# A change to a kernel

A Trainium2 kernel in raw Bass. Each change is traced through the code before it is run; then its result is given, and at the end why.

## The inputs

From the reference program:

~~~python
D_MODEL = 1024
BATCH = 1
SEQ = 512
DEPTH = 1
N_MEM = 256
CONV_CH = D_MODEL
CONV_WIDTH = 31
N_HEADS = 8
HEAD_DIM = D_MODEL // N_HEADS
ATTN_W = N_HEADS * HEAD_DIM
IDX_HEADS = 8
IDX_DIM = 64
TOPK_MAX = 256
Q_BLOCK = 128
X_HEADS = 4
X_HEAD_DIM = 128
X_W = X_HEADS * X_HEAD_DIM
D_FF = 4 * D_MODEL
EPS = 1e-6
IN_SIZES = (CONV_CH, CONV_CH, ATTN_W, ATTN_W, ATTN_W, IDX_HEADS * IDX_DIM, IDX_DIM, IDX_HEADS, D_MODEL, D_MODEL)
IN_WIDTH = sum(IN_SIZES)
ML_HEADS = 4
ML_QK = 64
ML_V = 128
ML_CONV = 4
ML_CHUNK = 64
MLA_HEADS = 8
MLA_NOPE = 64
MLA_ROPE = 32
MLA_V = 64
MLA_Q_RANK = 256
MLA_KV_RANK = 128
ROPE_THETA = 10000.0
D_FF_2 = 4 * D_MODEL
ML_WIDTH = ML_HEADS * ML_V
MLA_WIDTH = MLA_HEADS * MLA_V
MIX_WIDTH = ML_WIDTH + MLA_WIDTH
QK_COLS = 2 * ML_HEADS * ML_QK
GATE_COLS = 2 * ML_HEADS
IN_WIDTH_2 = QK_COLS + 2 * ML_WIDTH + GATE_COLS + MLA_Q_RANK + MLA_KV_RANK + MLA_ROPE
_drawn_inputs = setup_inputs
def setup_inputs(seed=0):
    out = dict(first_inputs(seed))
    for name, value in second_inputs(seed + 1).items():
        if name != "x":
            out[name + "_2"] = value
    return out
def setup_inputs(seed=0):
    import zlib
    import numpy as np
    out = dict(_drawn_inputs(seed))
    spreads = {}
    factors = {'norm_mix_g': 3.359,
     'b_gate': 8.0,
     'conv_ln_g': 5.128,
     'conv_ln_b': 5.342,
     'norm_x_g': 8.0,
     'norm_mem_g': 8.0,
     'conv_b_2': 15.195,
     'q_norm_2': 7.379,
     'kv_norm_2': 2.695,
     'norm_ffn_g': 4.187,
     'ml_head_norm_2': 7.511}
    for name, (base, spread) in spreads.items():
        noise = np.random.default_rng([zlib.crc32(name.encode()), seed]).standard_normal(out[name].shape)
        drawn = base * np.exp(spread * noise) if base else spread * noise
        out[name] = jnp.asarray(drawn.astype(out[name].dtype))
    for name, factor in factors.items():
        out[name] = (out[name] * factor).astype(out[name].dtype)
    return out
~~~

## The kernel

This version passes the check below. Parts that the changes do not touch are left out, as marked.

~~~python
from contextlib import ExitStack
import numpy as np
import concourse.bass as bass
from concourse import mybir
ALU = mybir.AluOpType
ACT = mybir.ActivationFunctionType
AX = mybir.AxisListType
F32 = mybir.dt.float32
F32R = mybir.dt.float32r
I32 = mybir.dt.int32
P = 128
D = 1024
KB = D // P
T = 512
TB = T // P
M = 256
MB = M // P
EPS = 1e-6
TAPS = 31
PAD = TAPS - 1
HEADS = 8
# ... lines 22 to 24 left out
XH = 4
# ... lines 26 to 34 left out
RING = 4
AHEAD = 3
X_FILLED = (0, 2, 3, 5, 6, 7, 8, 9)
POOL_ADDS = (0, 2, 4)
# ... lines 39 to 45 stand in the diff
_n = 0
for _name, _count in STAGES:
# ... lines 48 to 54 stand in the diff
_n = 0
for _name, _count in OUTS:
    O[_name] = _n
# ... lines 58 to 64 left out
COL = {}
_n = 0
for _name, _count in COLS:
    COL[_name] = _n
    _n += _count
NCOLS = _n
# ... lines 71 to 76 left out
NCONST = _n
# ... lines 78 to 85 left out
angles centred cn_hi_done cn_ready cn_scaled conv_done convact_ready cq_squared f_hi f_ready f_sq
floors_done gains_ready gate_step gated gates_done gates_turned gcols_done hg_hi hg_ready ki_split
kr_moved kv_keys_done kv_odd kv_values_done late_landed ln_added ln_hi ln_inv ln_root ln_scaled ln_silu ln_squared
# ... lines 89 to 95 stand in the diff
uq_out vm_rows wi_copied wi_turned x2_done x2_gained y_pool y_scaled y_written rows_done
"""
# ... lines 98 to 102 left out
BESIDE_BANK = 7
CONV_AT = {0: 0, 1: 2, 5: 1, 8: 3}
# ... lines 105 to 111 stand in the diff
        def sem(name):
            return ctx.enter_context(nc.semaphore(name))
        def at(name, shape, offset, dt=F32):
            return nc.alloc_sbuf_tensor_at(name, shape, dt, offset=offset)
        W0, A0, B0, C0 = 2048, 34816, 67584, 101376
        G0, H0, QK0, BIAS0, KX0, TMP0, CON0 = 134144, 166912, 183296, 191488, 199680, 207872, 220160
        w_hi = at("w_hi", [P, RING, 1024], W0, F32R)
        w_raw = at("w_raw", [P, RING, 1024], W0 + 16384)
        w_lo = at("w_lo", [P, RING, 1024], W0 + 16384, F32R)
        a_hi = at("a_hi", [P, KB, T], A0, F32R)
        a_lo = at("a_lo", [P, KB, T], A0 + 16384, F32R)
# ... lines 123 to 126 left out
        conv_in = at("conv_in", [P, KB, PAD + T], B0)
        conv_io = at("conv_io", [P, KB, T], B0 + 17408)
        gate_c = at("gate_c", [P, KB, T], G0)
        gate_a = at("gate_a", [P, KB, T], G0 + 16384)
        res = at("res", [P, KB, T], H0)
        values = at("values", [P, TB, D], H0)
# ... lines 133 to 137 left out
        bias = at("bias", [P, TB, T], BIAS0)
        kxT = at("kxT", [P, XH, M], KX0)
        vx = at("vx", [P, MB, XH * P], KX0 + 4096)
        probs = at("probs", [P, 2, T], TMP0 + 4096)
        probsT = at("probsT", [P, 2, T], TMP0 + 8192)
        cols = at("cols", [P, NCOLS], CON0)
        consts = at("consts", [P, NCONST], CON0 + 1792)
# ... lines 145 to 153 left out
        gcols = at("gcols", [P, 2, TB, ML_HEADS], small0 + 2528)
        fcols = at("fcols", [P, TB, ML_HEADS], small0 + 2656)
# ... lines 156 to 167 stand in the diff
        wi_rows = at("wi_rows", [P, T], C0 + 26624)
        relu = at("relu", [P, 2, T], TMP0)
        score = bias
# ... lines 171 to 214 left out
        def col(name, i=0, n=1, p0=0, p1=P):
            return cols[p0:p1, COL[name] + i:COL[name] + i + n]
# ... lines 217 to 221 left out
        ps = [ctx.enter_context(nc.psum_tensor(f"bank{i}", [P, 512], F32)) for i in range(8)]
        STAT = 4
        raw_landed = [sem(f"raw_landed{i}") for i in range(RING)]
        w_hi_done = sem("w_hi_done")
        w_lo_done = sem("w_lo_done")
# ... lines 227 to 235 stand in the diff
        block = ctx.enter_context(nc.Block())
        def w_slot(t, slot, k, n=P):
            return t[:, slot, k * n:(k + 1) * n]
        DSA_G, X_G, MLA_G = 0, HEADS, HEADS + XH
# ... lines 240 to 261 left out
            return ps[6 + U % 2] if U < 4 * MLA_G else ps[6]
        def wo_bank(j):
# ... lines 264 to 274 stand in the diff
                    sp.dma_start(w_raw[:, j, :],
                                 stream[bass.ds(RING * i + j, 1), :, :].rearrange("o p n -> (o p) n")
                                 ).then_inc(raw_landed[j], 16)
            for i in range(KB):
                if i in POOL_ADDS:
                    sp.wait_ge(sems["y_pool"], POOL_ADDS.index(i) + 1)
                else:
                    sp.wait_ge(sems["y_written"], len([j for j in range(i + 1) if j not in POOL_ADDS]))
                sp.dma_start(out[:, i, :], y_out[:, i, :]).then_inc(out_landed, 16)
            sp.wait_ge(out_landed, 16 * KB)
        @block.gpsimd
        def _(pool):
            nc.gpsimd.memset(conv_in[:, :, 0:PAD], 0.0).then_inc(sems["pad_zeroed"], 1)
            def remainder(c, j):
                pool.wait_ge(w_hi_done, c + 1)
                nc.gpsimd.tensor_tensor(w_lo[:, j, :], w_raw[:, j, :], w_hi[:, j, :].bitcast(F32),
# ... lines 291 to 297 stand in the diff
                remainder(c, c % RING)
            pool.wait_ge(sems["rstd_ready"], 8)
            for j in range(KB):
                nc.gpsimd.tensor_tensor(res[:, j, :], res[:, j, :], col("norm_final_g", j).to_broadcast([P, T]),
                                        ALU.mult).then_inc(sems["x2_gained"], 1)
            for j in range(KB):
                pool.wait_ge(sems["x2_gained"], j + 1)
                nc.gpsimd.tensor_tensor(res[:, j, :], res[:, j, :], rstd[:, :], ALU.mult).then_inc(sems["x2_done"], 1)
# ... lines 306 to 323 left out
                pool.wait_ge(sems["post_scaled"], j + 1)
                pool.wait_ge(sems["x2_done"], KB)
                nc.gpsimd.tensor_tensor(res[:, j, :], res[:, j, :], mixed[:, j, :], ALU.add
                                        ).then_inc(sems["post_added"], 1)
# ... lines 328 to 336 left out
        def _(pe):
            def mm(o, l, r, start=True, stop=True):
                return nc.tensor.matmul(o, l, r, start=start, stop=stop)
# ... lines 340 to 343 left out
            def bank_free(o, first=None):
                if (o if first is None else first) >= DVE_FROM + RING:
                    pe.wait_ge(evac_dve, o - RING + 1 - DVE_FROM)
                elif first is not None or RING <= o <= DVE_FROM:
                    pe.wait_ge(evac_act, o - RING + 1)
            def chunk(c, slot, o, bank, hi, lo, width=T, ready=None, base=0, first=None, ks=range(KB)):
                if ks[0] == 0:
                    pe.wait_ge(w_lo_done, c + 1)
                    if o is not None:
                        bank_free(o, first)
                for k in ks:
                    if ready is not None:
                        pe.wait_ge(ready, base + k + 1)
                    m = three(ps[bank][:, 0:width], w_slot(w_hi, slot, k), w_slot(w_lo, slot, k),
                              hi[:, k, 0:width], lo[:, k, 0:width], k == 0, k == KB - 1)
                if ks[-1] == KB - 1:
                    m.then_inc(chunk_done, 1)
# ... lines 361 to 371 left out
            def token_major(c0, o0, blocks, hi, lo, ready=None, base=0, beside=None):
                for t in range(RING):
                    slot = (c0 + t) % RING
                    if beside is not None:
                        beside(t)
                    pe.wait_ge(w_lo_done, c0 + t + 1)
                    for b in range(blocks):
                        if t == 0:
                            bank_free(o0 + b)
                        for kk in range(2):
                            k = 2 * t + kk
                            if ready is not None and b == 0:
                                pe.wait_ge(ready, base + k + 1)
                            o = ps[(o0 + b) % RING][:, :]
                            xh, xl = hi[:, k, b * P:(b + 1) * P], lo[:, k, b * P:(b + 1) * P]
                            wh, wl = w_slot(w_hi, slot, kk, T), w_slot(w_lo, slot, kk, T)
                            mm(o, xh, wh, k == 0, False)
                            mm(o, xh, wl, False, False)
                            m = mm(o, xl, wh, False, k == KB - 1)
                        if t == RING - 1 and b < blocks - 1:
                            m.then_inc(sems["rows_done"], 1)
                    m.then_inc(chunk_done, 1)
# ... lines 394 to 399 left out
            def token_scales(squares, src, n, part=None, last=None):
                if part in (None, 0):
                    pe.wait_ge(*squares)
                    if last is not None:
                        pe.wait_ge(*last[0])
                    for tb in range(TB):
                        b = slice(tb * P, (tb + 1) * P)
                        m = mm(ps[STAT][:, tb:tb + 1], src[:, b], ones[:, 0:1], True, last is None)
                        if last is not None:
                            m = mm(ps[STAT][:, tb:tb + 1], last[1][:, b], ones[:, 0:1], False, True)
                    m.then_inc(sems["stat_ready"], 1)
                if part in (None, 1):
                    pe.wait_ge(sems["spread_done"], n)
                    for tb in range(TB):
                        m = mm(ps[5][:, tb * P:(tb + 1) * P], ones, spread[:, tb, :])
                    m.then_inc(sems["scales_ready"], 1)
            def attend(G0, n_heads, score, value, hook=None):
# ... lines 417 to 420 left out
                        pe.wait_ge(sems["p_ready"], U - 1)
# ... lines 422 to 424 left out
                    pe.wait_ge(sems["p_scaled"], U + 1)
# ... lines 426 to 431 left out
                def values_out(n):
                    U, G, qb = 4 * G0 + n, G0 + n // 4, n % 4
                    pe.wait_ge(sems["pT_copied"], U + 1)
                    if qb == 0 and G > 0:
                        pe.wait_ge(sems["o_ready"], G)
                    nk = keys_of(G, qb) // P
                    for kb in range(nk):
                        m = mm(out_of(G)[0][:, qb * P:(qb + 1) * P], value(G, kb),
                               probsT[:, U % 2, kb * P:(kb + 1) * P], kb == 0, kb == nk - 1)
                    m.then_inc(sems["pv_done"], 1)
                scores(0)
                scores(1)
                for n in range(n_units):
# ... lines 445 to 447 left out
                        hook(n)
                    turn(n)
# ... lines 450 to 460 stand in the diff
            pe.wait_ge(sems["mem_added"], 3)
            mm(ps[4][:, 0:M], ones, mem_sq[:, 0, :])
            for b in range(MB):
                m = mm(ps[4][:, M + b:M + b + 1], mem_sq[:, 0, b * P:(b + 1) * P], ones[:, 0:1])
            m.then_inc(sems["stat_ready"], 1)
            pe.wait_ge(evac_act, O["KI"] + 1)
            pe.wait_ge(sems["stat_root"], 1)
            for tb in range(TB):
                m = nc.tensor.transpose(ps[5][:, tb * IDX_HEADS:(tb + 1) * IDX_HEADS],
# ... lines 470 to 475 stand in the diff
                if n >= 2:
                    pe.wait_ge(sems["relu_ready"], n - 1)
                o, keys, b = ps[6 + n % 2][:, 0:(qb + 1) * P], slice(0, (qb + 1) * P), slice(qb * P, (qb + 1) * P)
                if n == 0:
                    pe.wait_ge(sems["qi_split"], IDX_HEADS)
# ... lines 481 to 490 stand in the diff
                    pe.wait_ge(evac_act, o - 1 if n >= 2 else O["ATT"])
                chunk(c, c % RING, None, n % 2, a_hi, a_lo, ks=ks)
            def conv_out_chunk(j, ks=range(KB)):
                c = CH["CO"] + j
                if ks[0] == 0 and j < 2:
                    pe.wait_ge(evac_act, DVE_FROM)
                elif ks[0] == 0:
                    pe.wait_ge(evac_dve, j - 1)
                chunk(c, c % RING, None, j % 2, b_hi, b_lo, ready=sems["convact_ready"] if j == 0 else None, ks=ks)
            def dsa_score(G, qb, o):
                pe.wait_ge(evac_act, O["ATT"] + 2 * G + 2)
                return mm(o, qT[:, G % 2, qb * P:(qb + 1) * P], kT[:, G % 2, 0:(qb + 1) * P])
            def dsa_hook(n):
                near = range(LN_SILU_AT - 1, LN_SILU_AT + 2)
                for u in (near if n == LN_SILU_AT else [] if n in near else [n]):
                    filler, ks = (u - 2) // 2, range(4 * (u % 2), 4 * (u % 2) + 4)
                    if 0 <= filler < 2 * (HEADS - 2):
                        qk_chunk(4 + filler, ks)
                    elif filler >= 0:
                        conv_out_chunk(filler - 2 * (HEADS - 2), ks)
                if n in (LN_MEAN_AT, LN_VAR_AT):
                    pe.wait_ge(sems["ln_added"], (KB - 1) * (1 if n == LN_MEAN_AT else 2))
# ... lines 513 to 519 stand in the diff
                conv_out_chunk(j)
            pe.wait_ge(sems["ln_root"], 1)
            pe.wait_ge(evac_dve, KB)
            stage("AO", KB, c_hi, c_lo, ready=sems["o_ready"])
            stage("MX", KB, a_hi, a_lo, ready=sems["mix_ready"])
            def xq_chunk(h, ks=range(KB)):
# ... lines 526 to 528 left out
                chunk(CH["QX"] + h, (CH["QX"] + h) % RING, None, (3, 0, 1, 3)[h], b_hi, b_lo,
                      ready=sems["hg_ready"] if h == 0 else None, ks=ks)
# ... lines 531 to 654 left out
            def beside(n):
                for u in range(sum(BESIDE[:n]), sum(BESIDE[:n + 1])):
                    if u < TB * KB:
                        values_step(u // KB, u % KB)
                    else:
                        gate_step(u // KB - TB, u % KB)
            pe.wait_ge(evac_dve, O["OA"] - DVE_FROM)
            pe.wait_ge(sems["rstd_ready"], 8)
# ... lines 663 to 717 left out
                    pe.wait_ge(sems["q_roped"], h + 1)
# ... lines 719 to 751 left out
                mm(ps[STAT][:, :], ones, sq[:, k % 2, :], k == 0, k == KB - 1).then_inc(sems["post_summed"], 1)
            feed_forward("FF2", 1, 3, norm_pre_mlp)
            pe.wait_ge(sems["rstd_ready"], 10)
            token_scales((sems["ssq_added"], 5 * KB - 2), ssq, 3, last=((sems["res_sq"], 6 * KB), sq[:, (KB - 1) % 2, :]))
        @block.scalar
        def _(act):
# ... lines 758 to 764 left out
            def round_to(c):
                while rounded[0] <= min(c + AHEAD, CHUNKS - 1):
                    n = rounded[0]
                    round_chunk(n, n % RING, n // RING + 1)
                    rounded[0] += 1
            def root(n, dst, bank, scale, width=T, sums=None):
                if sums is None:
                    act.wait_ge(sems["stat_ready"], n + 1 if n < 9 else n)
                else:
                    act.wait_ge(*sums)
                A.activation(dst, ps[bank][:, 0:width], ACT.Sqrt, bias=eps, scale=scale).then_inc(sems["stat_root"], 1)
            def empty(c, o, dst, rows=slice(0, P), width=T, row_block=None):
                if row_block is None:
                    act.wait_ge(chunk_done, c + 1)
                else:
                    act.wait_ge(sems["rows_done"], row_block + 1)
                A.copy(dst, ps[o % RING][rows, 0:width]).then_inc(evac_act, 1)
            def attend(G0, n_heads, hook=None, after=None):
                n_units = 4 * n_heads
                def exps(n):
# ... lines 785 to 789 left out
                    A.activation(probs[:, U % 2, r], ps[4 + U % 2][:, r], ACT.Exp, bias=negmax[:, U % 2:U % 2 + 1],
                                 scale=-1.0, accum_out=rowsum[:, U % 2:U % 2 + 1]).then_inc(sems["p_ready"], 1)
# ... lines 792 to 795 left out
                        act.wait_ge(sems["pv_done"], U - 1)
                    r = slice(0, keys_of(G, qb))
                    A.copy(probsT[:, U % 2, r], turned_bank(U)[:, r]).then_inc(sems["pT_copied"], 1)
                def out_hi(G):
                    o, hi, _ = out_of(G)
                    act.wait_ge(sems["pv_done"], 4 * (G + 1))
                    if G == MLA_G + MLA_HEADS - 2:
                        act.wait_ge(chunk_done, CH["WO"])
                    A.copy(hi, o).then_inc(sems["o_hi"], 1)
                exps(0)
                exps(1)
                for n in range(n_units):
# ... lines 808 to 812 left out
                    if n % 4 == 0 and n >= 4:
                        out_hi(G0 + n // 4 - 1)
# ... lines 815 to 849 stand in the diff
                act.wait_ge(chunk_done, CH["QI"] + j + 1)
                bank = ps[(O["QI"] + j) % RING]
                A.copy(qi_parts[low, 2 * j, :], bank[low, :])
                A.copy(qi_parts[high, 2 * j + 1, :], bank[high, :]).then_inc(evac_act, 1)
            round_to(CH["KI"])
            act.wait_ge(chunk_done, CH["KI"] + 1)
# ... lines 856 to 858 left out
            A.mul(wi_rows[0:IDX_HEADS, :], bank[IDX_DIM:IDX_DIM + IDX_HEADS, :],
                  float(IDX_HEADS) ** -0.5).then_inc(evac_act, 1)
            for n in range(3 * IDX_HEADS):
                qb = 1 + n // IDX_HEADS
                act.wait_ge(sems["logits_ready"], n + 1)
                if n >= 2:
# ... lines 865 to 872 stand in the diff
                act.wait_ge(chunk_done, c + 1)
                if j % 2 == 0:
# ... lines 875 to 892 stand in the diff
                act.wait_ge(chunk_done, c + 1)
                dst = (qT if n % 2 == 0 else kT)[:, (n // 2) % 2, :]
                A.copy(dst, ps[n % 2][:, :]).then_inc(evac_act, 1)
            def dsa_hook(n):
# ... lines 897 to 903 left out
                if LN_MEAN_AT < n <= LN_MEAN_AT + KB // 2:
                    for k in range(2 * (n - LN_MEAN_AT) - 2, 2 * (n - LN_MEAN_AT)):
                        act.wait_ge(sems["centred"], k + 1)
                        A.activation(ln_sq[:, k, :], conv_io[:, k, :], ACT.Square).then_inc(sems["ln_squared"], 1)
# ... lines 908 to 923 left out
            act.wait_ge(sems["pv_done"], 4 * X_G)
# ... lines 925 to 937 left out
                    act.wait_ge(sems["post_summed"], i - 1)
                elif e == 5 and i < 2:
                    act.wait_ge(sems["post_summed"], KB - 1 + i)
# ... lines 941 to 989 left out
            act.wait_ge(sems["pv_done"], 4 * MLA_G)
# ... lines 991 to 1040 left out
                A.copy(qh[0:NOPE, 4 * t + 1, :], ps[(o + 2) % RING][NOPE:2 * NOPE, :]).then_inc(sems["q_moved"], 1)
                act.wait_ge(chunk_done, c + 1)
                A.copy(qh[0:NOPE, 4 * t + 3, :], ps[(o + 3) % RING][NOPE:2 * NOPE, :]).then_inc(sems["q_moved"], 1)
# ... lines 1044 to 1050 left out
                    A.copy(qh[rr, 4 * t + i, :], qrot[ROPE * i:ROPE * (i + 1), t, :]).then_inc(sems["q_roped"], 1)
# ... lines 1052 to 1055 left out
            def ml_step(h, st):
# ... lines 1057 to 1061 left out
                if 2 <= st < 2 + TB:
# ... lines 1063 to 1069 left out
                    if jb < TB - 1:
                        m = A.activation(decay[:, u % 2, P:T - jb * P], mrow[:, (jb + 1) * P:T], ACT.Exp,
                                         bias=g, scale=-1.0)
# ... lines 1073 to 1114 left out
                         (sems["post_added"], j) if j else (sems["post_first"], 1))
            root(9, rstd[:, :], STAT, 1.0 / D, sums=(sems["post_summed"], KB))
# ... lines 1117 to 1120 left out
        def _(dve):
# ... lines 1122 to 1126 left out
                V.reciprocal(t, t).then_inc(sems["rstd_ready"], 1)
                dve.wait_ge(sems["rstd_ready"], n + 1)
# ... lines 1129 to 1132 left out
            def token_scales(n, count):
                inverse(n, ncol[:, :])
                spread_columns(ncol, spread, sems["spread_done"])
                dve.wait_ge(sems["scales_ready"], count)
# ... lines 1137 to 1140 left out
            def attend(G0, n_heads, hook=None):
# ... lines 1142 to 1147 left out
                        dve.wait_ge(sems["p_ready"], U - 1)
# ... lines 1149 to 1152 left out
                def normalise(n):
                    U, G, qb = 4 * G0 + n, G0 + n // 4, n % 4
                    b = U % 2
                    dve.wait_ge(sems["p_ready"], U + 1)
# ... lines 1157 to 1159 left out
                    V.tensor_scalar(p, p, rowinv[:, b:b + 1], None, ALU.mult).then_inc(sems["p_scaled"], 1)
                mask(0)
                mask(1)
                for n in range(n_units):
# ... lines 1164 to 1168 left out
                    if n % 4 == 0 and n >= 4:
                        out_lo(G0 + n // 4 - 1)
# ... lines 1171 to 1198 stand in the diff
                bank = ps_of(O["QI"] + j)
                for n, (own, other) in enumerate(((low, high), (high, low))):
                    if j < 4:
                        V.tensor_tensor(qi_parts[other, 2 * j + n, :], bank[own, :],
                                        qi_parts[own, 2 * j + n, :].bitcast(F32), ALU.subtract
                                        ).then_inc(sems["qi_split"], 1)
# ... lines 1205 to 1208 left out
            V.tensor_tensor(mem_sq[:, :, :], mem_raw[:, :, :], mem_raw[:, :, :], ALU.mult).then_inc(sems["mem_squared"], 1)
# ... lines 1210 to 1233 left out
                V.tensor_tensor(s, s, con("bias", P, T - P), ALU.add).then_inc(sems["score_masked"], 1)
# ... lines 1235 to 1248 left out
            for b in range(1, TB):
                s = score[:, b, 0:(b + 1) * P]
# ... lines 1251 to 1271 stand in the diff
                        last = k == TAPS - 1
                        V.scalar_tensor_tensor(out=blk(conv_io, e, 0, T) if last else acc, in0=u, scalar=w,
                                               in1=acc, op0=ALU.mult, op1=ALU.add
                                               ).then_inc(sems["conv_done"] if last else sems["tap_done"], 1)
            def gate_conv(j):
                dve.wait_ge(chunk_done, CH["CO"] + j + 1)
                V.tensor_tensor(gate_c[:, j, :], ps[j % 2][:, :], gate_c[:, j, :], ALU.mult).then_inc(evac_dve, 1)
            def dsa_hook(n):
                beside = (n - 2) // 2 - 2 * (HEADS - 2)
# ... lines 1281 to 1284 left out
                if n == MEM_SCALE_AT + 1:
                    for h in range(XH):
                        V.tensor_tensor(kxT[:, h, :], kxT[:, h, :], mem_rstd[:, 0:M], ALU.mult
                                        ).then_inc(sems["mem_scaled"], 1)
                if n == MEM_SCALE_AT + 2:
# ... lines 1290 to 1300 stand in the diff
                    dve.wait_ge(sems["ln_sum"], 1)
                    for k in range(2 * (n - LN_MEAN_AT), 2 * (n - LN_MEAN_AT) + 2):
                        V.scalar_tensor_tensor(out=conv_io[:, k, :], in0=ps[3][:, :], scalar=-1.0 / D,
                                               in1=conv_io[:, k, :], op0=ALU.mult, op1=ALU.add
                                               ).then_inc(sems["centred"], 1)
                if LN_MEAN_AT < n <= LN_MEAN_AT + KB // 2:
                    for k in range(max(2 * (n - LN_MEAN_AT) - 2, 1), 2 * (n - LN_MEAN_AT)):
# ... lines 1308 to 1310 left out
                        V.tensor_tensor(ln_rstd[:, :], ln_sq[:, 0, :] if k == 1 else ln_rstd[:, :],
                                        ln_sq[:, k, :], ALU.add).then_inc(sems["ln_added"], 1)
                if n in (LN_VAR_AT + 1, LN_VAR_AT + 2):
                    dve.wait_ge(sems["ln_root"], 1)
                    half = ln_rstd[:, (n - LN_VAR_AT - 1) * (T // 2):(n - LN_VAR_AT) * (T // 2)]
                    V.reciprocal(half, half).then_inc(sems["ln_inv"], 1)
# ... lines 1317 to 1471 left out
            V.memset(qk_in[:, :, 0:ML_TAPS - 1], 0.0).then_inc(sems["qk_pad"], 1)
            dve.wait_ge(sems["qk_pad"], 1)
# ... lines 1474 to 1531 left out
                    dve.wait_ge(sems["q_moved"], 2 * t + i + 1)
# ... lines 1533 to 1639 left out
                                       in1=ps[5][:, :], op0=ALU.mult, op1=ALU.mult).then_inc(sems["post_scaled"], 1)
                if j == 0:
                    dve.wait_ge(sems["x2_done"], KB)
                    dve.wait_ge(sems["post_scaled"], 1)
                    V.tensor_tensor(res[:, 0, :], res[:, 0, :], mixed[:, 0, :], ALU.add).then_inc(sems["post_first"], 1)
# ... lines 1645 to 1666 left out
def _stream(i):
    w1, w2 = i["w_in"][0], i["w_in_2"][0]
    kv, chunks = i["wx_kv"][0], []
    def blocks(w, n, c0=0):
        chunks.extend(_block(w, slice(c0 + P * j, c0 + P * (j + 1))) for j in range(n))
    def rows(w, c0):
        chunks.extend(_block(w[2 * P * t:2 * P * (t + 1)], slice(c0, c0 + T)) for t in range(4))
    ca, cg, q0, k0, v0 = 0, D, 2 * D, 3 * D, 4 * D
    qi0 = 5 * D
# ... lines 1676 to 1693 stand in the diff
    blocks(i["w_conv_out"][0], KB)
    blocks(i["w_attn_out"][0], KB)
    blocks(i["w_mix_out"][0], KB)
# ... lines 1697 to 1788 left out
~~~

## The check

Each version is built for the chip and then run in the instruction-level simulator with its race detector on. The run must end, and the outputs must be finite and agree with the reference within bounds. A version can fail by a data race, a semaphore race, a deadlock, NaN or inf, wrong values, a read of memory that it has not written, or a refusal by the build. The simulator fills memory that was never written with NaN and refuses most reads of bytes that still belong to an earlier tile.

## Change 1, to the kernel above

~~~diff
--- before.py
+++ after.py
@@ -39,7 +39,7 @@
 MASKED = -3.0e38
 TAKEN = -3.4e38
 TAKEN_BELOW = -3.2e38
-STAGES = [("MK", 4), ("MV", 4), ("QI", 4), ("KI", 1), ("C", 16), ("G", 16), ("V", 8), ("ATT", 16),
+STAGES = [("V", 8), ("QI", 4), ("KI", 1), ("MK", 4), ("MV", 4), ("C", 16), ("G", 16), ("ATT", 16),
           ("CO", 8), ("AO", 8), ("MX", 8), ("QX", 4), ("OX", 4), ("FF1", 64), ("CQ", 2), ("CKV", 1),
           ("KR", 1), ("QK", 4), ("UQ", 2), ("UKV", 1), ("OA", 1), ("VM", 4), ("OM", 3), ("WO", 8), ("FF2", 64)]
 CH = {}
@@ -48,7 +48,7 @@
     CH[_name] = _n
     _n += _count
 CHUNKS = _n
-OUTS = [("MK", 4), ("MV", 2), ("QI", 4), ("KI", 1), ("C", 16), ("G", 16), ("V", 8), ("ATT", 16),
+OUTS = [("V", 8), ("QI", 4), ("KI", 1), ("MK", 4), ("MV", 2), ("C", 16), ("G", 16), ("ATT", 16),
         ("CO", 8), ("AO", 8), ("MX", 8), ("QX", 4), ("OX", 8), ("FF1", 64), ("CQ", 2), ("CKV", 1),
         ("KR", 1), ("QK", 4), ("UQ", 8), ("UKV", 8), ("OA", 1), ("VM", 4), ("OM", 3), ("WO", 8), ("FF2", 64)]
 O = {}
@@ -89,7 +89,7 @@
 ln_sum logits_ready mean2 mem_added mem_scaled mem_squared mix_added mix_hi mix_ready ml_conv ml_decay
 ml_den ml_diag ml_floor ml_gated ml_hi ml_inv ml_mrow ml_num ml_out ml_ready ml_root ml_rows ml_s ml_sT
 ml_scale ml_spread ml_sq ml_sum ml_var norm2 o_gated o_hi o_ready ox_first pT_copied pT_ready p_inv
-p_ready p_scaled pad_zeroed post_added post_first post_scaled post_summed pv_done q_moved q_roped qi_split qk_pad
+p_ready p_scaled pad_zeroed pool_added pool_gated post_added post_first post_scaled post_summed products pv_done q_moved q_roped qi_split qk_pad
 qk_silu relu_ready res_sq res_sqg rope_done rope_q rope_step row_step rstd_ready rt_cols rt_done
 rt_turned s_masked s_ready scales_ready score_added score_masked sines spread_done squares squares_added
 ssq_added ssqg_added start_hi start_ready start_scaled stat_ready stat_root tap_done topk_done topk_step
@@ -105,7 +105,13 @@
 SILU_AT = {4: (0, 2), 10: (1, 3)}
 KEYS_AT = {0: (1,), 4: (2, 3), 8: (4, 5), 10: (6, 7)}
 GATES_AT = 1
-LN_MEAN_AT, LN_VAR_AT, LN_SCALE_AT, LN_SILU_AT, LN_SPLIT_AT = 4, 9, 12, 16, 17
+LN_ADD_AT, LN_MEAN_AT, LN_VAR_AT, LN_SCALE_AT, LN_SILU_AT, LN_SPLIT_AT = 2, 6, 11, 14, 18, 19
+POOL_BLOCKS = 2
+PRODUCTS = 6
+POOL_TAPS = POOL_BLOCKS * (TAPS - 1)
+TAPS_FROM = 4
+TAPS_AT = [3] * 4 + [2] * 24
+assert sum(TAPS_AT) == POOL_TAPS and TAPS_FROM + len(TAPS_AT) == 32
 MEM_SCALE_AT = 26
 def program(nc, stream, xT, memT, cols_in, consts_in, pos_in, out):
     with ExitStack() as ctx:
@@ -156,12 +162,16 @@
         mcol = at("mcol", [P, 4, TB], small0 + 2720)
         ncol = at("ncol", [P, TB], small0 + 2784)
         spread = at("spread", [P, TB, P], TMP0 + 8192)
-        mem_raw = at("mem_raw", [P, KB, M], G0)
-        mem_sq = at("mem_sq", [P, KB, M], G0 + 8192)
-        mem_hi = at("mem_hi", [P, KB, M], G0 + 16384, F32R)
-        mem_lo = at("mem_lo", [P, KB, M], G0 + 24576, F32R)
+        x_raw = at("x_raw", [P, KB, T], G0)
+        xu_hi = at("xu_hi", [P, KB, T], C0, F32R)
+        xu_lo = at("xu_lo", [P, KB, T], C0 + 16384, F32R)
+        mem_raw = at("mem_raw", [P, KB, M], G0 + 16384)
+        mem_sq = at("mem_sq", [P, KB, M], G0 + 24576)
+        mem_hi = at("mem_hi", [P, KB, M], B0 + 17408, F32R)
+        mem_lo = at("mem_lo", [P, KB, M], B0 + 25600, F32R)
         mem_rstd = at("mem_rstd", [P, M + MB], TMP0)
-        x_sq = at("x_sq", [P, KB, T], C0)
+        x_sq = at("x_sq", [P, KB, T], B0 + 17408)
+        product = at("product", [P, PRODUCTS, T], C0 + 20480)
         qi_parts = at("qi_parts", [P, IDX_HEADS, T], C0, F32R)
         ki_hi = at("ki_hi", [P, T], C0 + 16384, F32R)
         ki_lo = at("ki_lo", [P, T], C0 + 18432, F32R)
@@ -227,9 +237,10 @@
         chunk_done = sem("chunk_done")
         evac_act = sem("evac_act")
         evac_dve = sem("evac_dve")
+        cols_landed = sem("cols_landed")
         consts_landed = sem("consts_landed")
         mem_landed = sem("mem_landed")
-        x_landed = sem("x_landed")
+        x_landed = [sem(f"x_landed{i}") for i in range(RING)]
         x_again = sem("x_landed_again")
         out_landed = sem("out_landed")
         sems = {n: sem(n) for n in SEMAPHORES.split()}
@@ -264,11 +275,12 @@
             return ps[(BESIDE_BANK, 6)[j] if j < 2 else (O["WO"] + j) % RING]
         @block.sync
         def _(sp):
-            for j in range(RING):
+            for j, pieces in enumerate(((0, 1), (2,), (3,), ())):
                 sp.dma_start(w_raw[:, j, :], stream[j]).then_inc(raw_landed[j], 16)
-                if j == 0:
-                    sp.dma_start(mem_raw[:, :, :], memT).then_inc(mem_landed, 16)
-            sp.dma_start(res[:, :, :], xT).then_inc(x_landed, 16)
+                for i in pieces:
+                    sp.dma_start(x_raw[:, 2 * i:2 * i + 2, :], xT[:, 2 * i:2 * i + 2, :]).then_inc(x_landed[i], 16)
+            sp.dma_start(consts[:, :], consts_in).then_inc(consts_landed, 16)
+            sp.dma_start(mem_raw[:, :, :], memT).then_inc(mem_landed, 16)
             with sp.Fori(1, CHUNKS // RING) as i:
                 for j in range(RING):
                     sp.wait_ge(chunk_done, RING * i + j - (RING - 1))
@@ -291,7 +303,32 @@
                                         ALU.subtract).then_inc(w_lo_done, 1)
             last = CH["FF2"] // RING
             mix = CH["WO"] // RING
-            with pool.Fori(0, CH["OA"] // RING) as i:
+            with pool.Fori(0, CH["C"] // RING) as i:
+                for j in range(RING):
+                    remainder(RING * i + j, j)
+            for c in range(CH["C"] // RING * RING, CH["C"] + TAPS_FROM + AHEAD):
+                remainder(c, c % RING)
+            for j in range(POOL_BLOCKS):
+                if j == 0:
+                    pool.wait_ge(evac_act, O["C"] + 2 * POOL_BLOCKS)
+                nc.gpsimd.tensor_tensor(conv_in[:, j, PAD:], conv_in[:, j, PAD:], conv_io[:, j, :], ALU.mult
+                                        ).then_inc(sems["pool_gated"], 1)
+            added = 0
+            for i, count in enumerate(TAPS_AT):
+                c = CH["C"] + TAPS_FROM + AHEAD + i
+                remainder(c, c % RING)
+                for _ in range(count):
+                    j = added % POOL_BLOCKS
+                    pool.wait_ge(sems["products"], POOL_BLOCKS + added + 1)
+                    if added >= POOL_BLOCKS:
+                        pool.wait_ge(sems["pool_added"], added - POOL_BLOCKS + 1)
+                    nc.gpsimd.tensor_tensor(conv_io[:, j, :], conv_io[:, j, :], product[:, added % PRODUCTS, :], ALU.add
+                                            ).then_inc(sems["pool_added"], 1)
+                    added += 1
+            after = CH["ATT"] + AHEAD
+            for c in range(after, -(-after // RING) * RING):
+                remainder(c, c % RING)
+            with pool.Fori(-(-after // RING), CH["OA"] // RING) as i:
                 for j in range(RING):
                     remainder(RING * i + j, j)
             for c in range(CH["OA"], CH["OM"]):
@@ -450,11 +487,15 @@
                     if n >= 1:
                         values_out(n - 1)
                 values_out(n_units - 1)
-            pe.wait_ge(consts_landed, 32)
-            for j in range(4):
-                chunk(CH["MK"] + j, j, O["MK"] + j, j, mem_hi, mem_lo, M, sems["start_ready"] if j == 0 else None)
-            token_major(CH["MV"], O["MV"], MB, mem_hi, mem_lo,
-                        beside=lambda t: token_scales((sems["squares_added"], KB - 1), x_sq[:, 0, :], 1, t - 1))
+            def x_scales(part, when):
+                def beside(t):
+                    if t == when:
+                        if part == 0:
+                            pe.wait_ge(consts_landed, 16)
+                        token_scales((sems["squares_added"], KB - 1), x_sq[:, 0, :], 1, part)
+                return beside
+            token_major(CH["V"], O["V"], TB, xu_hi, xu_lo, sems["start_ready"], 0, x_scales(0, 3))
+            token_major(CH["V"] + 4, O["V"] + 4, TB, xu_hi, xu_lo, beside=x_scales(1, 0))
             stage("QI", 4, a_hi, a_lo, T, sems["start_ready"], KB)
             pe.wait_ge(sems["qi_split"], 2)
             stage("KI", 1, a_hi, a_lo)
@@ -470,6 +511,28 @@
                                         wi_rows[0:IDX_HEADS, tb * P:(tb + 1) * P],
                                         ident[0:IDX_HEADS, 0:IDX_HEADS])
             m.then_inc(sems["wi_turned"], 1)
+            def mem_keys(j, part):
+                c, o = CH["MK"] + j, O["MK"] + j
+                ks = (range(0, 3), range(3, 6), range(6, 8))[part]
+                chunk(c, c % RING, o, o % RING, mem_hi, mem_lo, M, sems["start_ready"] if j == 0 else None, 2 * KB,
+                      ks=ks)
+            def mem_values(t, b):
+                c, o = CH["MV"] + t, O["MV"] + b
+                if b == 0:
+                    pe.wait_ge(w_lo_done, c + 1)
+                if t == 0:
+                    bank_free(o)
+                for kk in range(2):
+                    k = 2 * t + kk
+                    xh, xl = mem_hi[:, k, b * P:(b + 1) * P], mem_lo[:, k, b * P:(b + 1) * P]
+                    wh, wl = w_slot(w_hi, c % RING, kk, T), w_slot(w_lo, c % RING, kk, T)
+                    mm(ps[o % RING][:, :], xh, wh, k == 0, False)
+                    mm(ps[o % RING][:, :], xh, wl, False, False)
+                    m = mm(ps[o % RING][:, :], xl, wh, False, k == KB - 1)
+                if t == RING - 1 and b < MB - 1:
+                    m.then_inc(sems["rows_done"], 1)
+                elif b == MB - 1:
+                    m.then_inc(chunk_done, 1)
             for n in range(3 * IDX_HEADS):
                 qb, h = 1 + n // IDX_HEADS, n % IDX_HEADS
                 r = slice(IDX_DIM * (h % 2), IDX_DIM * (h % 2) + IDX_DIM)
@@ -481,10 +544,12 @@
                     pe.wait_ge(sems["ki_split"], 2)
                 mm(o, qi_parts[:, h, b], ki_hi[:, keys], True, False)
                 mm(o, qi_parts[r, h, b], ki_lo[r, keys], False, True).then_inc(sems["logits_ready"], 1)
+                if n < 12:
+                    mem_keys(n // 3, n % 3)
+                elif n % 3 < MB:
+                    mem_values(n // 3 - 4, n % 3)
             stage("C", 16, a_hi, a_lo)
             stage("G", 16, a_hi, a_lo)
-            for half in range(2):
-                token_major(CH["V"] + 4 * half, O["V"] + 4 * half, TB, a_hi, a_lo)
             def qk_chunk(n, ks=range(KB)):
                 c, o = CH["ATT"] + n, O["ATT"] + n
                 if ks[0] == 0:
@@ -513,7 +578,7 @@
                     mm(ps[3][:, :], ones, ln_rstd[:, :]).then_inc(sems["ln_sum"], 1)
             for n in range(4):
                 qk_chunk(n)
-            pe.wait_ge(sems["conv_done"], KB)
+            pe.wait_ge(sems["conv_done"], KB - POOL_BLOCKS)
             attend(DSA_G, HEADS, dsa_score,
                    lambda G, kb: values[:, kb, G * P:(G + 1) * P], dsa_hook)
             for j in range(CO_BESIDE, KB):
@@ -815,35 +880,47 @@
                     if after is not None:
                         after(n)
                 out_hi(G0 + n_heads - 1)
-            act.dma_start(cols[:, :], cols_in).then_inc(consts_landed, 16)
-            act.dma_start(consts[:, :], consts_in).then_inc(consts_landed, 16)
+            act.dma_start(cols[:, :], cols_in).then_inc(cols_landed, 16)
             round_to(-AHEAD)
-            act.wait_ge(consts_landed, 32)
+            act.wait_ge(cols_landed, 16)
+            for i in range(RING):
+                act.wait_ge(x_landed[i], 16)
+                for k in (2 * i, 2 * i + 1):
+                    A.activation(xu_hi[:, k, :], x_raw[:, k, :], ACT.Copy, scale=col("norm_mix_g", k)
+                                 ).then_inc(sems["start_hi"], 1)
+                if i < RING - 1:
+                    round_to(i + 1 - AHEAD)
+                for k in (2 * i, 2 * i + 1):
+                    A.activation(x_sq[:, k, :], x_raw[:, k, :], ACT.Square).then_inc(sems["squares"], 1)
+            round_to(CH["V"] + 1)
+            act.wait_ge(consts_landed, 16)
+            root(0, ncol[:, :], STAT, 1.0 / D, TB)
+            round_to(CH["V"] + 2)
+            def values_out(half):
+                for b in range(TB):
+                    if b < TB - 1:
+                        act.wait_ge(sems["rows_done"], half * (TB - 1) + b + 1)
+                    else:
+                        act.wait_ge(chunk_done, CH["V"] + 4 * half + 4)
+                    if half == 0 and b == 0:
+                        act.wait_ge(sems["rstd_ready"], 1)
+                    A.activation(values[:, b, half * T:(half + 1) * T], ps[(O["V"] + 4 * half + b) % RING][:, :], ACT.Copy,
+                                 scale=ncol[:, b:b + 1]).then_inc(evac_act, 1)
+            values_out(0)
+            round_to(CH["V"] + 4)
+            for k in range(KB):
+                act.wait_ge(sems["start_scaled"], k + 1)
+                A.copy(a_hi[:, k, :], x_raw[:, k, :]).then_inc(sems["start_hi"], 1)
+                if k == 3:
+                    round_to(CH["V"] + 5)
             act.wait_ge(mem_landed, 16)
             for k in range(KB):
                 A.activation(mem_hi[:, k, :], mem_raw[:, k, :], ACT.Copy, scale=col("norm_mem_g", k)
                              ).then_inc(sems["start_hi"], 1)
-                if k % 4 == 3:
-                    round_to(1 + k // 4 - AHEAD)
-            round_to(0)
-            act.wait_ge(x_landed, 16)
-            for k in range(KB):
-                A.activation(x_sq[:, k, :], res[:, k, :], ACT.Square).then_inc(sems["squares"], 1)
-                if k == 1:
-                    empty(CH["MK"], O["MK"], kxT[:, 0, :], width=M)
-                    round_to(CH["MK"] + 1)
-            for j in range(1, XH):
-                empty(CH["MK"] + j, O["MK"] + j, kxT[:, j, :], width=M)
-                if j == 2:
-                    root(0, ncol[:, :], STAT, 1.0 / D, TB)
-                round_to(CH["MK"] + j + 1)
-            for k in range(KB):
-                act.wait_ge(sems["start_scaled"], k + 1)
-                A.copy(a_hi[:, k, :], res[:, k, :]).then_inc(sems["start_hi"], 1)
-                if k % 2 == 0:
-                    round_to(CH["MV"] + 1 + k // 2)
-            for b in range(MB):
-                empty(CH["MV"] + 3, O["MV"] + b, vx[:, b, :], row_block=b if b < MB - 1 else None)
+                if k == 3:
+                    round_to(CH["V"] + 6)
+            round_to(CH["V"] + 7)
+            values_out(1)
             low, high = slice(0, IDX_DIM), slice(IDX_DIM, 2 * IDX_DIM)
             for j in range(4):
                 round_to(CH["QI"] + j)
@@ -865,8 +942,32 @@
                     act.wait_ge(sems["score_added"], n - 1)
                 A.activation(relu[:, n % 2, 0:(qb + 1) * P], ps[6 + n % 2][:, 0:(qb + 1) * P], ACT.Relu,
                              scale=float(IDX_DIM) ** -0.5).then_inc(sems["relu_ready"], 1)
+                if n % 3 == 0:
+                    i = n // 3 - 1
+                    if 0 <= i < 4:
+                        empty(CH["MK"] + i, O["MK"] + i, kxT[:, i, :], width=M)
+                    round_to(CH["MK"] + i + 1)
+            for b in range(MB):
+                empty(CH["MV"] + 3, O["MV"] + b, vx[:, b, :], row_block=2 * (TB - 1) if b < MB - 1 else None)
             act.wait_ge(sems["score_added"], 3 * IDX_HEADS)
             root(1, mem_rstd[:, :], 4, 1.0 / D, M + MB)
+            made = [0]
+            def make_products(i):
+                if not 0 <= i < len(TAPS_AT):
+                    return
+                if i == 0:
+                    for j in range(POOL_BLOCKS):
+                        act.wait_ge(sems["pool_gated"], j + 1)
+                        A.activation(conv_io[:, j, :], conv_in[:, j, 0:T], ACT.Identity, bias=col("conv_b", j),
+                                     scale=col("conv_w", j * TAPS)).then_inc(sems["products"], 1)
+                for _ in range(TAPS_AT[i]):
+                    n = made[0]
+                    j, k = n % POOL_BLOCKS, 1 + n // POOL_BLOCKS
+                    if n >= PRODUCTS:
+                        act.wait_ge(sems["pool_added"], n - PRODUCTS + 1)
+                    A.activation(product[:, n % PRODUCTS, :], conv_in[:, j, k:k + T], ACT.Copy,
+                                 scale=col("conv_w", j * TAPS + k)).then_inc(sems["products"], 1)
+                    made[0] += 1
             for j in range(16):
                 c, o = CH["C"] + j, O["C"] + j
                 round_to(c)
@@ -875,18 +976,14 @@
                     A.activation(conv_io[:, j // 2, :], ps[o % RING][:, :], ACT.Sigmoid).then_inc(evac_act, 1)
                 else:
                     A.copy(conv_in[:, j // 2, PAD:PAD + T], ps[o % RING][:, :]).then_inc(evac_act, 1)
+                make_products(j - TAPS_FROM)
             for j in range(16):
                 c, o = CH["G"] + j, O["G"] + j
                 round_to(c)
                 act.wait_ge(chunk_done, c + 1)
                 gate = (gate_c if j < KB else gate_a)[:, j % KB, :]
                 A.activation(gate, ps[o % RING][:, :], ACT.Sigmoid, bias=col("b_gate", j)).then_inc(evac_act, 1)
-            for half in range(2):
-                for t in range(4):
-                    round_to(CH["V"] + 4 * half + t)
-                for b in range(TB):
-                    empty(CH["V"] + 4 * half + 3, O["V"] + 4 * half + b, values[:, b, half * T:(half + 1) * T],
-                          row_block=MB - 1 + half * (TB - 1) + b if b < TB - 1 else None)
+                make_products(16 + j - TAPS_FROM)
             def empty_qk(n):
                 c = CH["ATT"] + n
                 round_to(c)
@@ -1171,28 +1268,39 @@
                 out_lo(G0 + n_heads - 1)
             def split_x(k):
                 dve.wait_ge(sems["start_hi"], KB + k + 1)
-                V.tensor_tensor(a_lo[:, k, :], res[:, k, :], a_hi[:, k, :].bitcast(F32), ALU.subtract
+                V.tensor_tensor(a_lo[:, k, :], x_raw[:, k, :], a_hi[:, k, :].bitcast(F32), ALU.subtract
                                 ).then_inc(sems["start_ready"], 1)
-            dve.wait_ge(consts_landed, 32)
+            def add_start(k):
+                dve.wait_ge(sems["squares"], k + 1)
+                if k >= 2:
+                    dve.wait_ge(sems["squares_added"], k - 1)
+                V.tensor_tensor(x_sq[:, 0, :], x_sq[:, 0, :], x_sq[:, k, :], ALU.add).then_inc(sems["squares_added"], 1)
+            dve.wait_ge(cols_landed, 16)
             V.tensor_tensor(g2g[:, :], col("norm_final_g", 0, KB), col("norm_pre_mix_2", 0, KB), ALU.mult
                             ).then_inc(sems["gains_ready"], 1)
             for k in range(KB):
                 dve.wait_ge(sems["start_hi"], k + 1)
-                V.scalar_tensor_tensor(out=mem_lo[:, k, :], in0=mem_raw[:, k, :], scalar=col("norm_mem_g", k),
-                                       in1=mem_hi[:, k, :].bitcast(F32), op0=ALU.mult, op1=ALU.subtract
+                V.scalar_tensor_tensor(out=xu_lo[:, k, :], in0=x_raw[:, k, :], scalar=col("norm_mix_g", k),
+                                       in1=xu_hi[:, k, :].bitcast(F32), op0=ALU.mult, op1=ALU.subtract
                                        ).then_inc(sems["start_ready"], 1)
-            for k in range(1, KB):
-                dve.wait_ge(sems["squares"], k + 1)
-                if k >= 2:
-                    dve.wait_ge(sems["squares_added"], k - 1)
-                V.tensor_tensor(x_sq[:, 0, :], x_sq[:, 0, :], x_sq[:, k, :], ALU.add).then_inc(sems["squares_added"], 1)
+                if k >= 3 and k % 2 == 1:
+                    for i in range(max(k - 3, 1), k - 1):
+                        add_start(i)
+            for i in range(KB - 2, KB):
+                add_start(i)
+            dve.wait_ge(consts_landed, 16)
             token_scales(0, 1)
             for k in range(KB):
-                V.scalar_tensor_tensor(out=res[:, k, :], in0=res[:, k, :], scalar=col("norm_mix_g", k),
+                V.scalar_tensor_tensor(out=x_raw[:, k, :], in0=x_raw[:, k, :], scalar=col("norm_mix_g", k),
                                        in1=ps[5][:, :], op0=ALU.mult, op1=ALU.mult).then_inc(sems["start_scaled"], 1)
                 if k >= 1:
                     split_x(k - 1)
             split_x(KB - 1)
+            for k in range(KB):
+                dve.wait_ge(sems["start_hi"], 2 * KB + k + 1)
+                V.scalar_tensor_tensor(out=mem_lo[:, k, :], in0=mem_raw[:, k, :], scalar=col("norm_mem_g", k),
+                                       in1=mem_hi[:, k, :].bitcast(F32), op0=ALU.mult, op1=ALU.subtract
+                                       ).then_inc(sems["start_ready"], 1)
             low, high = slice(0, IDX_DIM), slice(IDX_DIM, 2 * IDX_DIM)
             def split_indexer(j):
                 dve.wait_ge(evac_act, O["QI"] + j + 1)
@@ -1251,21 +1359,21 @@
                 V.tensor_scalar(s, s, TAKEN_BELOW, MASKED, ALU.is_gt, ALU.mult).then_inc(sems["topk_done"], 1)
             dve.wait_ge(sems["pad_zeroed"], 1)
             dve.wait_ge(sems["stat_root"], 2)
-            with dve.Fori(0, KB // 2) as r:
+            with dve.Fori(0, (KB - POOL_BLOCKS) // 2) as r:
                 def blk(t, e, a, b):
-                    return t[:, bass.ds(2 * r + e, 1), a:b].rearrange("p o n -> p (o n)")
+                    return t[:, bass.ds(2 * r + (POOL_BLOCKS + e), 1), a:b].rearrange("p o n -> p (o n)")
                 for e in range(2):
-                    dve.wait_ge(evac_act, 4 * r + (O["C"] + 2 * e + 2))
+                    dve.wait_ge(evac_act, 4 * r + (O["C"] + 2 * (POOL_BLOCKS + e) + 2))
                     u = blk(conv_in, e, PAD, PAD + T)
                     V.tensor_tensor(u, u, blk(conv_io, e, 0, T), ALU.mult).then_inc(sems["gated"], 1)
                 for k in range(TAPS):
                     for e in range(2):
                         acc = ps[4 + e][:, :]
                         u = blk(conv_in, e, k, k + T)
-                        w = cols[:, bass.ds((2 * r + e) * TAPS + (COL["conv_w"] + k), 1)]
+                        w = cols[:, bass.ds((2 * r + (POOL_BLOCKS + e)) * TAPS + (COL["conv_w"] + k), 1)]
                         if k == 0:
                             dve.wait_ge(sems["gated"], 2 * r + (e + 1))
-                            V.tensor_scalar(acc, u, w, cols[:, bass.ds(2 * r + (COL["conv_b"] + e), 1)],
+                            V.tensor_scalar(acc, u, w, cols[:, bass.ds(2 * r + (COL["conv_b"] + POOL_BLOCKS + e), 1)],
                                             ALU.mult, ALU.add).then_inc(sems["tap_done"], 1)
                             continue
                         dve.wait_ge(sems["tap_done"], 2 * (TAPS - 1) * r + (2 * (k - 1) + e + 1))
@@ -1290,11 +1398,12 @@
                     for b in range(MB):
                         V.tensor_scalar(vx[:, b, :], vx[:, b, :], mem_rstd[:, M + b:M + b + 1], None, ALU.mult
                                         ).then_inc(sems["mem_scaled"], 1)
-                if n < LN_MEAN_AT:
-                    for k in range(max(2 * n, 1), 2 * n + 2):
+                if LN_ADD_AT <= n < LN_MEAN_AT:
+                    for k in range(max(2 * (n - LN_ADD_AT), 1), 2 * (n - LN_ADD_AT) + 2):
                         if k >= 2:
                             dve.wait_ge(sems["ln_added"], k - 1)
-                        dve.wait_ge(sems["conv_done"], KB)
+                        dve.wait_ge(sems["conv_done"], KB - POOL_BLOCKS)
+                        dve.wait_ge(sems["pool_added"], POOL_TAPS)
                         V.tensor_tensor(ln_rstd[:, :], conv_io[:, 0, :] if k == 1 else ln_rstd[:, :],
                                         conv_io[:, k, :], ALU.add).then_inc(sems["ln_added"], 1)
                 if 0 <= n - LN_MEAN_AT < KB // 2:
@@ -1676,18 +1785,18 @@
     ki0 = qi0 + IDX_HEADS * IDX_DIM
     wi0 = ki0 + IDX_DIM
     g0 = wi0 + IDX_HEADS
-    blocks(kv, 4)
-    rows(kv, T)
+    rows(w1, v0)
+    rows(w1, v0 + T)
     blocks(w1, 4, qi0)
     ki = np.zeros((D, P), w1.dtype)
     ki[:, 0:IDX_DIM + IDX_HEADS] = w1[:, ki0:g0]
     blocks(ki, 1)
+    blocks(kv, 4)
+    rows(kv, T)
     for j in range(KB):
         blocks(w1, 1, cg + P * j)
         blocks(w1, 1, ca + P * j)
     blocks(w1, 16, g0)
-    rows(w1, v0)
-    rows(w1, v0 + T)
     for h in range(HEADS):
         blocks(w1, 1, q0 + P * h)
         blocks(w1, 1, k0 + P * h)
~~~

### Trace

1. Hunks in order.
- STAGES/OUTS: V moves to the front and MK, MV go behind KI. CH becomes V 0, QI 8, KI 12, MK 13, MV 17, C 21, G 37, ATT 53. O becomes V 0, QI 8, KI 12, MK 13, MV 17, C 19, G 35, ATT 51.
- Semaphores: pool_added, pool_gated, products, cols_landed, and four x_landed.
- Constants: LN_ADD_AT 2, and the LN stages move from 4/9/12/16/17 to 6/11/14/18/19. New tap tables.
- Buffers: x_raw, xu_hi/lo, mem_*, x_sq, product.
- SP: split x loads, with consts on its queue.
- Pool: remainders mixed with gating and tap adds for blocks 0 and 1.
- PE: V from unnormalised x, MK/MV inside the logits loop, conv_done wait 6.
- ACT: new prologue, values scaled by ncol, mem evacuations, products.
- DVE: new prologue, conv on blocks 2..7, LN adds from n=2.
- Host stream: same reorder.

2. Buffers. x_raw spans 134144..150528, mem_raw ends at 158720, mem_sq ends at 166912 = H0. xu_hi/xu_lo fill 101376..134144. x_sq, mem_hi+mem_lo and conv_io share 84992..101376. mem_hi is written after ACT passes `wait_ge(sems["start_scaled"], k + 1)`. That follows scales_ready, hence squares_added 7 and PE's read of x_sq[0]. conv_io is written after chunk_done 22, past all MK/MV matmuls. product is 121856..134144 and covers wi_rows, whose transposes precede C on PE. Whether a top-k scratch lies there is in left-out lines.

3. Prologue counts. start_hi is 8 (xu), 16 (a_hi), 24 (mem). start_ready runs 8, 16, 24. QI uses base KB and MK uses base 2*KB, so they match. Rounding: -3 gives chunk 0, and the x loop gives 1, 2, 3. `round_to(CH["V"] + 1)` rounds 4 after chunk_done 1, which needs only start_ready 2. PE's part 0 at t=3 precedes its w_lo_done wait, root 0 answers, and DVE raises rstd_ready 1. Part 1 runs at t=0 of the second half. Values: rows_done 1..3 then chunk_done 4; second half 4..6 then 8. The MV row wait is 2*3+1 = 7. All are met.

4. Do consts arrive before use? PE waits consts_landed 16 before `ones`, ACT before root, and DVE before token_scales. The target 16 matches the single DMA.

5. Logits loop. MK j runs at n=3j..3j+2. ACT empties MK i at n=3i+3, after `chunk_done` 14+i. MV t ends at n=13, 16, 19, 22. ACT at n=21 rounds chunk 23 and needs chunk_done 20, given at PE n=19. Bank 17%4=1 needs evac 14 (MK0) and 18%4=2 needs 15 (MK1), both already made. C's first chunk o=19 waits evac 16. No cycle here.

6. Pool and products. The Fori covers chunks 0..19, then 20..27. Gating waits evac 23, reached at C j=3, where ACT has rounded chunk 27. Step i=0 takes chunk 28, rounded at j=4, then products 3..5. ACT's product n=6 at i=2 waits pool_added 1, from Pool step 0. Middle: i=12 handles chunk 40 = 37+3 at G j=0. Last: i=27 handles chunk 55, and 56 starts the Fori at 14. Total taps are 12+48 = 60. The last tap is k=30, reading columns 30..541 of 542. Slot reuse waits for add n-6. The operands are all SBUF, so Pool may take them. ACT reads the zero pad after pool_gated. The memset is earlier in Pool's queue, each core keeps its own partitions, and the gating instruction completes only when all cores have finished.

7. DVE conv: r = 0..2 covers blocks 2..7, with evac target O["C"]+6 for block 2. `gated` and tap_done stay relative to r. conv_done reaches 6 and the waits ask for 6. LN adds at n=2..5 give k=1..7. They wait pool_added 60, before PE's LN_MEAN_AT hook at n=6. c_lo overlaps product only from head 2, written after n=2 on DVE, so this is ordered.

8. The shifted hooks on PE remain. Does moving LN_SILU_AT to 18 disturb the q/k fillers? The code is `near = range(LN_SILU_AT - 1, LN_SILU_AT + 2)` and `for u in (near if n == LN_SILU_AT else [] if n in near else [n])`. Now near is 17, 18, 19. Hook 17 issues nothing, hook 18 issues u=17, 18, 19, and hook 19 nothing. Each u gives `filler, ks = (u - 2) // 2, range(4 * (u % 2), ...)`:
- u=16: filler 7, k 0..3, qk_chunk 11.
- u=17: filler 7, k 4..7, qk_chunk 11. This half carries `m.then_inc(chunk_done, 1)`.
- u=18, 19: filler 8, qk_chunk 12.
So qk_chunk 11 finishes only in hook(18), where it used to finish in hook(16).

9. Who needs qk_chunk 11? It is head 5's key chunk. `dsa_score` does `pe.wait_ge(evac_act, O["ATT"] + 2 * G + 2)`. For G=5 the target is 51+12 = 63, evacuation of q/k chunks 0..11. Unit 20 is the first unit of head 5.

10. When is scores(20) issued relative to hook(18)? `scores(0)` and `scores(1)` stand before the loop, so iteration n issues scores(n+2). The two lines that issue it are left out, but their place is bounded. The loop header is line 444, 445..447 are omitted, 448 is `hook(n)`, 449 is `turn(n)`, and 450..451 are `if n >= 1: values_out(n - 1)`. Line 447 must be the guard on hook, leaving 445..446 for the guarded scores call. It therefore precedes hook(n).

11. Run n=18 on PE. scores(20) waits evac_act 63. Chunks 0..10 have been evacuated, so the value can be at most 62. ACT's `empty_qk(11)` must wait for chunk_done of chunk 64, count 65. PE raises that only at the end of u=17, inside hook(18), behind its own wait. No other visible evac_act increment comes in this span: conv evacuations use evac_dve, attention copies use other semaphores. PE and ACT wait on each other.

12. Check with the old value 16: near was 15, 16, 17, all issued in hook(16). scores(18) at n=16 is head 4 and needs chunk 9, filler 5, u=12, 13. scores(20) at n=18 then finds chunk 11 issued. An unshifted u=17 would also be in time at n=17. The two-unit move puts it one iteration too late.

13. Weighing. The reorder, buffers, Pool taps and counts close. The fault is the filler half deferred past the score that needs it, certain on every schedule given the position found in step 10. The residue of doubt is the unprinted loop lines. The forecast is a hang in the first attention at unit 18.

Verdict before the run: it deadlocks (chance of passing: 13 in 100).

### Result

The version deadlocked.

~~~text
DeadlockException: Deadlock detected!
simulate(): machine quiescent with 34 timeline(s) still parked — deadlock:
  core 0 I-10504: parked on SemWait { wait: SyncWait { sync_type: semaphore, id: 217, ant_name: Some("s_ready"), wait_mode: sem_ge_imm, wait_value: Some(21), wait_reg: None }, receive_overhead_ns: 11 }
  core 0 I-12289: parked on SemWait { wait: SyncWait { sync_type: semaphore, id: 106, ant_name: Some("chunk_done"), wait_mode: sem_ge_reg, wait_value: None, wait_reg: Some("SP_tmp_173") }, receive_overhead_ns: 0 }
  core 0 I-2041: parked on SemWait { wait: SyncWait { sync_type: semaphore, id: 107, ant_name: Some("evac_act"), wait_mode: sem_ge_imm, wait_value: Some(63), wait_reg: None }, receive_overhead_ns: 29 }
  core 0 I-531: parked on SemWait { wait: SyncWait { sync_type: semaphore, id: 104, a
~~~

## Trying a fix

Step 11 found this fault: the message's `evac_act` wait for 63 is `scores(20)`, and `s_ready` 21 is that unit's missing score. The mend restores the two-stage shift's phase within a head of four units, moving `LN_SILU_AT` to 20 and `LN_SPLIT_AT` to 21.

~~~diff
--- before.py
+++ after.py
@@ -106,5 +106,5 @@
 KEYS_AT = {0: (1,), 4: (2, 3), 8: (4, 5), 10: (6, 7)}
 GATES_AT = 1
-LN_ADD_AT, LN_MEAN_AT, LN_VAR_AT, LN_SCALE_AT, LN_SILU_AT, LN_SPLIT_AT = 2, 6, 11, 14, 18, 19
+LN_ADD_AT, LN_MEAN_AT, LN_VAR_AT, LN_SCALE_AT, LN_SILU_AT, LN_SPLIT_AT = 2, 6, 11, 14, 20, 21
 POOL_BLOCKS = 2
 PRODUCTS = 6
~~~

Hook 17 again ends q/k chunk 11 before `scores(20)`. Hook 20 issues u=19, 20, 21, ending chunk 13 before iteration 22 scores unit 24, as 16 did one head earlier. Scaling from 14 likely ends by 17. The split must feed `conv_out_chunk(0)` at hook 26; two blocks per unit from 21 would end at 24. The unprinted LN lines, and a later fault the hang hid, are the risk, smaller than the gain. Chance of passing: 77 in 100.

The patched version deadlocked.

~~~text
DeadlockException: Deadlock detected!
simulate(): machine quiescent with 26 timeline(s) still parked — deadlock:
  core 0 I-10589: parked on SemWait { wait: SyncWait { sync_type: semaphore, id: 106, ant_name: Some("chunk_done"), wait_mode: sem_ge_imm, wait_value: Some(70), wait_reg: None }, receive_overhead_ns: 7 }
  core 0 I-10590: parked on DeviceAcquire { device: Engine { engine: DVE, component: WAIT_STAGE }, role: OTHER, parts: DeviceParts { mask: 65535, mode: 0 } }
  core 0 I-10591: parked on DeviceAcquire { device: Engine { engine: DVE, component: WAIT_STAGE }, role: OTHER, parts: DeviceParts { mask: 65535, mode: 0 } }
  core 0 I-10592: parked on DeviceAcquire { device: Engine { engine: DVE, component: WAIT_STAGE }, role: OTHER, parts: DeviceParts { mask: 65535, mode: 0 } }
[cut]
~~~

### A second try, on top of the first

The first fault is gone, but the patch fell short: its split came too late. The printed `chunk_done` 70 is a wait on DVE: `CH["CO"]` is 69, so it fits `gate_conv(0)`. PE issues chunk 69 as filler 12, u=26 and 27, and each k waits for `convact_ready`. Base 17 was in time; 21, four units later, likely leaves blocks to split after `gate_conv(0)` in DVE's own order, so DVE waits for PE and PE for DVE. The rest is cut. A repair needs a silu phase that frees chunk 11 by hook 17, and an early split. The unpatched kernel's 4, 9, 12, 16, 17 gave both; `LN_ADD_AT` becomes 0, two units apart from each later stage no longer moved. The `pool_added` wait stays and orders the Pool's blocks.

~~~diff
--- before.py
+++ after.py
@@ -106,5 +106,5 @@
 KEYS_AT = {0: (1,), 4: (2, 3), 8: (4, 5), 10: (6, 7)}
 GATES_AT = 1
-LN_ADD_AT, LN_MEAN_AT, LN_VAR_AT, LN_SCALE_AT, LN_SILU_AT, LN_SPLIT_AT = 2, 6, 11, 14, 20, 21
+LN_ADD_AT, LN_MEAN_AT, LN_VAR_AT, LN_SCALE_AT, LN_SILU_AT, LN_SPLIT_AT = 0, 4, 9, 12, 16, 17
 POOL_BLOCKS = 2
 PRODUCTS = 6
~~~

Every layer norm stage stands where the passing kernel had it, so hook 16 issues u=17 before `scores(20)`, and the split ends before `gate_conv(0)`. DVE now waits for `pool_added` 60 at n=0. The last step needs chunk 55, which ACT rounds with C and G, and products made there, all ahead of attention, so no cycle arises. A wrong value or race that the hangs hid is what remains. Chance of passing: 88 in 100.

The patched version passed the check.

The pass confirms that the patch's stage positions avoid both deadlocks, and that starting the layer norm adds at n=0 is safe in the simulator; it was not run on a chip. The patch cures the fault. It keeps the stream reorder and the Pool's taps but gives up the two-unit delay: DVE now waits for all 60 Pool adds in its first hook. How the split's blocks spread over the units remains a guess at left-out lines, in both tries. That the late split made the first try hang is likewise inferred: the printed part of its message shows DVE's wait for `chunk_done` 70 but not what PE waits for.

## Why change 1 failed

The deciding rule is in the code: an in-order queue must not wait on a count that only its own later instruction can bring about. Before the change `LN_SILU_AT` was 16, so hook 16 completed head 5's key chunk two iterations before that head's first score.

The first try most likely met the same rule on a second path, through two queues. Stages that feed `conv_out_chunk(0)` through `convact_ready` have a deadline too: what DVE itself has to do for them must stand ahead of its wait for that chunk in its own queue. Split position 21 most likely broke this; 17 keeps it.

A chip would hang as well, since the Trainium skill has MATMULs in program order and names unsatisfiable semaphore waits as a cause of hangs. Not run on a chip.

The trace in hindsight. Steps 8 to 11 decided it, and they hold.

Step 10 inferred the place of the score call from omitted lines ("Line 447 must be the guard on hook"); the parked waits bear it out. Step 7's claim about `c_lo` and head 2 rests on lines left out, and step 2 left a possible top-k scratch open. The first deadlock settles neither, but the patched version keeps the buffer layout and passed the check.

The trace stopped at unit 18 and did not follow the split to its use in `conv_out_chunk(0)`, the deadline on which the first try likely failed.

To carry over. When a hook index that also batches or skips filler work is moved, list which filler each hook then issues and compare it with the first wait on the same queue that needs that filler's result. Then check the last hook by which the moved stage's own result is needed.
